# A change to a kernel

A Trainium2 kernel in raw Bass. Each change is traced through the code before it is run; then its result is given, and at the end why.

## The inputs

From the reference program:

~~~python
D_MODEL = 1024
BATCH = 1
SEQ = 1024
DEPTH = 1
D_CONV = 512
CONV_K = 3
N_HEADS = 8
HEAD_DIM = 64
D_ATTN = N_HEADS * HEAD_DIM
N_IDX_HEADS = 8
IDX_DIM = 64
TOPK_MAX = 256
Q_BLOCK = 128
N_BUCKETS = 32
MAX_EXACT = 16
MAX_DISTANCE = 128
D_FF = -(-8 * D_MODEL // (3 * 256)) * 256
EPS = 1e-6
PROJ_SIZES = (
    D_CONV, D_CONV, D_CONV,
    D_ATTN, HEAD_DIM, HEAD_DIM,
    N_IDX_HEADS * IDX_DIM, IDX_DIM,
    N_IDX_HEADS,
    D_MODEL, D_MODEL,
)
N_PROJ = int(sum(PROJ_SIZES))
PROJ_SPLITS = [int(v) for v in np.cumsum(PROJ_SIZES)[:-1]]
DEPTH_2 = 2
N_A = DEPTH_2 // 2
N_B = DEPTH_2 - N_A
EXPAND = 2
A_WIDTH = EXPAND * D_MODEL
POOL_WINDOWS = (2, 4, 8, 16)
N_POOL_GROUPS = len(POOL_WINDOWS)
GROUP_WIDTH = A_WIDTH // N_POOL_GROUPS
N_HEADS_2 = D_MODEL // HEAD_DIM
N_KV_HEADS = max(1, N_HEADS_2 // 8)
GQA_GROUPS = N_HEADS_2 // N_KV_HEADS
B_WIDTH = N_HEADS_2 * HEAD_DIM
WINDOW = 128
BLOCK = 128
NEG_INF = -1e30
_drawn_inputs = setup_inputs
def setup_inputs(seed=0):
    out = dict(first_inputs(seed))
    for name, value in second_inputs(seed + 1).items():
        if name != "x":
            out[name + "_2"] = value
    return out
def setup_inputs(seed=0):
    import zlib
    import numpy as np
    out = dict(_drawn_inputs(seed))
    spreads = {}
    factors = {'b_gate': 8.0,
     'g_ffn': 4.18,
     'g_final': 2.687,
     'norm_g_2': 4.14,
     'ada_b_2': 3.817,
     'a_scale_2': 3.036,
     'kv_norm_g_2': 8.0,
     'kv_ada_b_2': 8.0,
     'b_sinks_2': 37.023,
     'rel_bias_2': 3.197}
    for name, (base, spread) in spreads.items():
        noise = np.random.default_rng([zlib.crc32(name.encode()), seed]).standard_normal(out[name].shape)
        drawn = base * np.exp(spread * noise) if base else spread * noise
        out[name] = __import__('jax').numpy.asarray(drawn.astype(out[name].dtype))
    for name, factor in factors.items():
        out[name] = (out[name] * factor).astype(out[name].dtype)
    return out
~~~

## The kernel

This version passes the check below. Parts that the changes do not touch are left out, as marked.

~~~python
from contextlib import ExitStack
import numpy as np
import concourse.bass as bass
from concourse import mybir
F32 = mybir.dt.float32
FR = mybir.dt.float32r
ALU = mybir.AluOpType
ACT = mybir.ActivationFunctionType
AXX = mybir.AxisListType.X
S = 1024
NT = 8
DFF = 2816
# ... lines 13 to 15 left out
NEG = -1.0e30
# ... lines 17 to 19 left out
V_GMIX, V_GFFN, V_GFIN, V_NORM, V_ADAB, V_KVG, V_KVB, V_SCALE, V_GATE, V_CONV, V_C, V_FIN2 = (
    0, 8, 16, 24, 40, 88, 96, 112, 128, 144, 156, 164)
V_ALL = 172
class Tok:
    __slots__ = ("eng", "idx", "sem", "val", "needed")
    def __init__(self, eng=None, idx=None, sem=None, val=None):
        self.eng, self.idx, self.sem, self.val, self.needed = eng, idx, sem, val, False
class Later:
    def matmul(self, *a, **k):
        return lambda e: e.matmul(*a, **k)
    def transpose(self, *a, **k):
        return lambda e: e.transpose(*a, **k)
    def activation(self, *a, **k):
        return lambda e: e.activation(*a, **k)
    def tensor_tensor(self, *a, **k):
        return lambda e: e.tensor_tensor(*a, **k)
    def scalar_tensor_tensor(self, *a, **k):
        return lambda e: e.scalar_tensor_tensor(*a, **k)
    def tensor_scalar(self, *a, **k):
        return lambda e: e.tensor_scalar(*a, **k)
    def tensor_copy(self, *a, **k):
        return lambda e: e.tensor_copy(*a, **k)
    def reciprocal(self, *a, **k):
        return lambda e: e.reciprocal(*a, **k)
    def memset(self, *a, **k):
        return lambda e: e.memset(*a, **k)
    def affine_select(self, *a, **k):
        return lambda e: e.affine_select(*a, **k)
    def max(self, *a, **k):
        return lambda e: e.max(*a, **k)
    def match_replace(self, *a, **k):
        return lambda e: e.match_replace(*a, **k)
    def tensor_tensor_reduce(self, *a, **k):
        return lambda e: e.tensor_tensor_reduce(*a, **k)
    def tensor_reduce(self, *a, **k):
        return lambda e: e.tensor_reduce(*a, **k)
LATER = Later()
class Queues:
# ... lines 58 to 60 left out
    def op(self, eng, fn, *after):
        fn = fn(LATER)
        t = Tok(eng, len(self.q[eng]))
        self.q[eng].append((fn, flat(after), t, None))
        return t
    def load(self, out, in_, sem, *after, eng="sp"):
        self.dma[sem] = self.dma.get(sem, 0) + 16
        t = Tok(sem=sem, val=self.dma[sem])
        self.q[eng].append((lambda e: e.dma_start(out, in_), flat(after), t, sem))
        return t
    def last(self, *engs):
        return [self.q[e][-1][2] for e in engs if self.q[e]]
    def emit(self, nc, ctx):
# ... lines 74 to 79 left out
        for e, q in self.q.items():
            n = 0
            for _, _, t, sem in q:
                if sem is None and t.needed:
# ... lines 84 to 87 left out
        def run(e, name):
            seen = {}
            for fn, after, t, sem in self.q[name]:
# ... lines 91 to 95 left out
                if sem is not None:
# ... lines 97 to 106 left out
        def _(e):
            run(e, "pe")
        @block.scalar
        def _(e):
            run(e, "act")
        @block.vector
        def _(e):
            run(e, "dve")
        @block.gpsimd
        def _(e):
# ... lines 117 to 127 left out
class Slot:
    def __init__(self, t, name):
        self.t, self.name, self.free = t, name, []
class Ring:
    def __init__(self, slots):
        self.slots, self.n = slots, 0
    def take(self):
        s = self.slots[self.n % len(self.slots)]
        self.n += 1
        return s
class Net:
    def __init__(self, nc, A, out, consts, plan, mem):
        self.nc, self.A, self.out, self.C, self.plan, self.mem = nc, A, out, consts, plan, mem
        self.Q = Queues()
        self.units = []
        self.n_dma = self.n_split = 0
# ... lines 144 to 149 stand in the diff
            self.mem[key] = self.nc.alloc_sbuf_tensor_at(
                name, [parts, cols], dt, offset=BASE + tile * T + off)
        return self.mem[key]
    def main(self, name, i, dt=F32, cols=S, off=0):
        return self.at(name, MAIN + i, cols, dt, off)
    def dram(self, name, shape):
        if name not in self.mem:
            self.mem[name] = self.nc.dram_tensor(name, shape, F32)
        return self.mem[name].ap()
    def setup(self):
        self.raw = [Slot(self.at(f"raw{i}", i), f"raw{i}") for i in range(3)]
        self.wh = [Slot(self.at(f"wh{i}", 3 + i, dt=FR), f"wh{i}") for i in range(3)]
        self.wl = [Slot(self.at(f"wl{i}", 6 + i, dt=FR), f"wl{i}") for i in range(3)]
        self.tmp = Ring([Slot(self.at(f"tmp{i}", 10 + i), f"tmp{i}") for i in range(5)])
        if "ps" not in self.mem:
            self.mem["ps"] = [self.nc.alloc_psum_tensor(f"ps{i}", [128, S], F32) for i in range(4)]
        self.ps = Ring([Slot(t, f"ps{i}") for i, t in enumerate(self.mem["ps"])])
# ... lines 167 to 171 left out
        self.ident = small("ident", 128)
        self.ones = small("ones", 128)
        self.flip = small("flip", 128)
        self.vec = small("vec", V_ALL)
        self.mod = small("mod", 64)
        self.gs = small("gs", 24)
        self.iw = small("iw", 64)
        self.cact = small("cact", 8)
        self.r8 = small("r8", 16)
        self.eps = small("eps", 1)
        self.st = small("st", 128)
        self.m8 = small("m8", 16)
        self.sk = small("sk", 16)
        self.invc = small("invc", 16 * 4)
        assert o[0] <= T, o[0]
        self.oneh = self.at("oneh", 51, 384, parts=32)
# ... lines 188 to 203 stand in the diff
        v, h, lo = raw.t[:, 0:cols], wh.t[:, 0:cols], wl.t[:, 0:cols]
        a = self.Q.op("act", lambda e: e.activation(h, v, ACT.Copy), self.loaded[j], wh.free)
        eng = self.lo_eng
# ... lines 207 to 230 stand in the diff
        return [(lambda t: t[:, 0:nk * n].rearrange("p (k n) -> p k n", k=nk), src)]
    def gemm(self, unit, nk, n, acts, col0=0, m=128):
        wh, wl, toks = unit
        ps = self.ps.take()
        WH = wh.t[:, 0:nk * n].rearrange("p (k n) -> p k n", k=nk)
        WL = wl.t[:, 0:nk * n].rearrange("p (k n) -> p k n", k=nk)
        first = list(toks) + list(ps.free)
        ps.free = []
        for k in range(nk):
            hi, lo, atok = acts[k]
            wk, lk = WH[:, k, col0:col0 + m], WL[:, k, col0:col0 + m]
            seq = [(wk, hi, 0), (wk, hi, 1), (wk, lo, 0), (wk, lo, 1), (lk, hi, 0), (lk, hi, 1)]
            for i, (w, a, h) in enumerate(seq):
                o, r = ps.t[0:m, h * 512:h * 512 + 512], a[:, h * 512:h * 512 + 512]
                t = self.Q.op("pe", lambda e, o=o, w=w, r=r, s=(k == 0 and i < 2), z=(k == nk - 1 and i >= 4):
# ... lines 246 to 252 stand in the diff
                      a, after, free)
        return [a, b]
    def split_ps(self, src, hi, lo, *after, scale=1.0, free=()):
        a = self.Q.op("act", lambda e: e.activation(hi, src, ACT.Copy, scale=scale), after, free)
        b = self.Q.op("dve", lambda e: e.scalar_tensor_tensor(
            out=lo, in0=src, scalar=scale, in1=hi.bitcast(F32), op0=ALU.mult, op1=ALU.subtract), a, free)
        return [a, b]
    def prods(self, o, L, R, first, last, after):
        seq = [(L[0], R[0]), (L[0], R[1]), (L[1], R[0])]
        for i, (a, b) in enumerate(seq):
            t = self.Q.op("pe", lambda e, a=a, b=b, s=(first and i == 0), z=(last and i == 2):
                          e.matmul(o, a, b, start=s, stop=z), after if i == 0 else None)
        return t
    def rstd(self, X, xtok):
        Q = self.Q
# ... lines 268 to 282 left out
        ps = self.ps.take()
# ... lines 284 to 287 left out
        ps.free = []
        a = Q.op("act", lambda e: e.activation(self.r8[:, 0:8], ps.t[:, 0:8], ACT.Sqrt,
                                               bias=self.eps[:, 0:1], scale=1.0 / S), m, Q.last("dve"))
        r = Q.op("dve", lambda e: e.reciprocal(self.r8[:, 8:16], self.r8[:, 0:8]), a)
        ps.free = [a]
# ... lines 293 to 304 left out
        rb.free = []
        acc.free, dg.free = [m], [m2]
        return rb, m2
    def scaled(self, X, xtok, rb, rtok, g, hi, lo, free, shift=None):
        Q, toks = self.Q, []
        for j in range(NT):
            s = self.tmp.take()
            a = Q.op("dve", lambda e, j=j, s=s: e.scalar_tensor_tensor(
                out=s.t[:, :], in0=X[j][:, :], scalar=g(j), in1=rb.t[:, :], op0=ALU.mult, op1=ALU.mult),
                xtok[j], rtok, s.free)
            if shift is not None:
                a2 = Q.op("act", lambda e, j=j, s=s: e.activation(s.t[:, :], s.t[:, :], ACT.Identity,
# ... lines 317 to 323 stand in the diff
        return toks
    def acts(self, hi, lo, toks):
        return [(h, l, t) for h, l, t in zip(hi, lo, toks)]
    def build(self):
        Q, A = self.Q, self.A
        self.loaded, self.ready, self.n_w = {}, {}, 0
        self.setup()
        C = self.C
        c0 = [Q.load(self.ident[:, :], C["ident"], "c"), Q.load(self.flip[:, :], C["flip"], "c"), Q.load(self.oneh[:, :], C["oneh"], "c"),
              Q.load(self.rel[:, 0:8], A["rel_bias"], "c"), Q.load(self.rel[:, 8:24], A["rel_bias_2"], "c"),
# ... lines 334 to 339 left out
        for name, r in rows:
# ... lines 341 to 348 left out
            src = flatv.rearrange("(r p) -> r p", p=128)
# ... lines 350 to 358 left out
        X = [self.main(f"xt{j}", 16 + j) for j in range(NT)]
# ... lines 360 to 362 left out
        ps = self.ps.take()
# ... lines 364 to 366 left out
        vv = Q.op("dve", lambda e: e.tensor_copy(self.vec[:, :], ps.t[:, 0:V_ALL]), tv)
        ps.free = [vv]
        va.free = vb.free = [tv]
        vec = lambda base: (lambda j: self.vec[:, base + j:base + j + 1])
        ca = Q.op("act", lambda e: e.activation(self.cact[:, :], self.vec[:, V_C:V_C + 8], ACT.Silu), vv)
        ps = self.ps.take()
# ... lines 373 to 375 left out
        ps.free = [t]
# ... lines 377 to 380 left out
        hi = [self.main(f"ah{j}", j, FR) for j in range(NT)]
        lo = [self.main(f"al{j}", 8 + j, FR) for j in range(NT)]
# ... lines 383 to 385 left out
        qh = [self.main(f"qh{j}", 16 + j, FR) for j in range(4)]
        ql = [self.main(f"ql{j}", 20 + j, FR) for j in range(4)]
        KE, KO, LE, LO = (self.main(f"kp{i}", 24 + i, FR) for i in range(4))
# ... lines 389 to 392 left out
        ps, t = self.gemm(u, 8, 72, h, m=72)
        t = Q.op("act", lambda e, ps=ps: e.activation(kt[0:72, :], ps.t[0:72, :], ACT.Copy), t, dead)
        ps.free = [t]
        ktt = self.k_pads(kt, kt2, (KE, LE, KO, LO), [t, zz], "swap0", [])
        ps = self.ps.take()
# ... lines 398 to 405 left out
        ps.free = [t]
        iwt = t
        qt = []
# ... lines 409 to 414 left out
        smt = {}
# ... lines 416 to 419 left out
        SM = [SMt[:, off[b]:off[b + 1]] for b in range(NT)]
# ... lines 421 to 457 left out
        for j in range(4):
# ... lines 459 to 481 left out
            t2 = Q.op("act", lambda e, ps=ps, x3=x3: e.activation(x3.t[:, :], ps.t[:, :], ACT.Copy), t, x3.free)
# ... lines 483 to 489 left out
        for j in range(16):
# ... lines 491 to 493 left out
            t = Q.op("act", lambda e, ps=ps, g=g, j=j: e.activation(g.t[:, :], ps.t[:, :], ACT.Sigmoid,
                                                                   bias=vec(V_GATE)(j)), t, g.free, vv)
# ... lines 496 to 499 left out
        ps, t = self.gemm(u, 8, 128, h)
        t = Q.op("act", lambda e, ps=ps: e.activation(kt[:, :], ps.t[:, :], ACT.Copy), t, ktt)
        ps.free = [t]
        kvt = t
        ktt = self.k_pads(kt, kt2, (KE, LE, KO, LO), [t], "swap1", index_done)
        qt = []
        for j in range(4):
            u = self.unit(self.w8(W, C_Q + 128 * j))
            ps, t = self.gemm(u, 8, 128, h)
            s = self.tmp.take()
            t = Q.op("act", lambda e, ps=ps, s=s: e.activation(s.t[:, :], ps.t[:, :], ACT.Copy), t, s.free)
            ps.free = [t]
            t = self.split(s.t[:, :], qh[j][:, :], ql[j][:, :], t, free=index_done)
# ... lines 513 to 530 stand in the diff
        oh = [self.main(f"oh{j}", 8 + j, FR) for j in range(4)]
        ol = [self.main(f"ol{j}", 12 + j, FR) for j in range(4)]
        zz = self.zero_v([(VE, 64), (VLE, 64), (VO, 0), (VLO, 0)], projected)
# ... lines 534 to 601 stand in the diff
        ctk = []
        for j in range(4):
            s = self.tmp.take()
            t = Q.load(s.t[:, :], cv[j * 128:j * 128 + 128, :], "ld_" + s.name, s.free, cvt[j])
            t = self.split(s.t[:, :], ch[j][:, :], cl[j][:, :], t, free=attended)
            s.free = t
            ctk.append(t)
        mtile = [24 + j for j in range(12)] + [0, 1, 2, 3]
        mh = [self.main(f"mh{j}", mtile[j], FR) for j in range(8)]
# ... lines 611 to 613 left out
        for j in range(8):
# ... lines 615 to 621 left out
            t2 = Q.load(s2.t[:, :], gd_[1024 + j * 128:1024 + j * 128 + 128, :], "ld_" + s2.name, s2.free, gt[8 + j])
            t = Q.op("dve", lambda e, s=s, ya=ya: e.tensor_tensor(s.t[:, :], ya.t[:, :], s.t[:, :], ALU.mult), t, ta)
            ya.free = [t]
            t2 = Q.op("dve", lambda e, s2=s2, yb=yb: e.tensor_tensor(s2.t[:, :], yb.t[:, :], s2.t[:, :], ALU.mult), t2, tb)
# ... lines 626 to 634 left out
        X = [self.main(f"X{j}", 8 + j) for j in range(NT)]
# ... lines 636 to 645 left out
        hi = [self.main(f"bh{j}", 16 + j, FR) for j in range(NT)]
        lo = [self.main(f"bl{j}", 24 + j, FR) for j in range(NT)]
        gtile = [32, 33, 34, 35, 0, 1, 2, 3, 4, 5, 6, 7]
        self.G = Ring([Slot((self.main(f"gh{i}", gtile[i], FR), self.main(f"gl{i}", gtile[6 + i], FR)), f"g{i}")
                       for i in range(6)])
        rb, rtok = self.rstd(X, xtok)
        done = Q.last("pe")
        for s in self.G.slots:
# ... lines 654 to 659 stand in the diff
        for gi, gn in enumerate(groups):
            tiles = []
            for i in range(gn):
                f = base + i
                u = self.unit(self.w8(A["w_ffn_gate"][0], 128 * f))
                pg, tg = self.gemm(u, 8, 128, h)
                u = self.unit(self.w8(A["w_ffn_up"][0], 128 * f))
                pu, tu = self.gemm(u, 8, 128, h)
                tiles.append(self.glu(pg, tg, pu, tu))
                if i == 0 and pend is not None:
                    self.down(pend, A["w_ffn_down"][0], X, xtok)
# ... lines 671 to 676 stand in the diff
                out=X[j][:, :], in0=X[j][:, :], scalar=vec(V_GFIN)(j), in1=rb.t[:, :], op0=ALU.mult, op1=ALU.mult),
                xtok[j], rtok)]
        rb.free = xtok[7]
        rb, rtok = self.rstd(X, xtok)
        gs = lambda i: (lambda j: self.gs[:, 8 * i + j:8 * i + j + 1])
        md = lambda c: (lambda j: self.mod[:, c + j:c + j + 1])
        htok = self.scaled(X, xtok, rb, rtok, gs(0), hi, lo, Q.last("pe"), shift=md(0))
        h = self.acts(hi, lo, htok)
        Wi = A["a_w_in_2"][0]
        pend = None
        for g in range(4):
            pt = []
# ... lines 689 to 696 left out
            def gated(i, py, ty, pz, tz):
# ... lines 698 to 700 left out
                sc = vec(V_SCALE)(4 * g + i)
# ... lines 702 to 733 left out
        ps, t = self.gemm(u, 8, 128, h)
        t1 = Q.op("act", lambda e, ps=ps: e.activation(kx0[0:64, :], ps.t[0:64, :], ACT.Copy), t, pooled_done)
        t1 = Q.op("act", lambda e, ps=ps: e.activation(kx1[64:128, :], ps.t[64:128, :], ACT.Copy), t, pooled_done)
        ps.free = [t1]
# ... lines 738 to 740 left out
        ps, t = self.gemm(u, 8, 128, h)
        vtt = Q.op("act", lambda e, ps=ps: e.activation(vt_[:, :], ps.t[:, :], ACT.Copy), t, pooled_done)
        ps.free = [vtt]
# ... lines 744 to 748 left out
        qd = self.dram("qd", [2048, S])
        qdt = []
# ... lines 751 to 761 left out
        qz_done = [Q.last("pe", "dve", "act"), xst, htok]
        KP = [self.main(f"k2p{i}", 16 + i, FR) for i in range(4)]
        VP = [self.main(f"v2p{i}", 20 + i, FR) for i in range(4)]
        T2 = self.main("t2", 24, cols=2048)
        ptb = [(self.main(f"p2h{i}", 26 + i, FR), self.main(f"p2l{i}", 28 + i, FR)) for i in range(2)]
        ptf = [qz_done, qz_done]
        qtile = [30, 31, 35, 0]
        qb = [(self.main(f"q2h{i}", qtile[i], FR), self.main(f"q2l{i}", qtile[2 + i], FR)) for i in range(2)]
        qf = [qz_done, qz_done]
        otile = [5, 1, 2, 3, 6, 7, 8, 9, 10, 11, 12, 13, 14, 15, 32, 4]
        oh = [self.main(f"o2h{j}", otile[j], FR) for j in range(8)]
        ol = [self.main(f"o2l{j}", otile[8 + j], FR) for j in range(8)]
# ... lines 774 to 784 stand in the diff
                    sl = slice(half, half + 64)
                    kpt += self.split(kx[sl, :], H[sl, :], Lw[sl, :], kxt, zz, free=prev, eng="dve")
# ... lines 787 to 878 stand in the diff
        for j in range(8):
            u = self.unit(self.w8(A["b_w_out_2"][0], 128 * j))
            ps, t = self.gemm(u, 8, 128, self.acts(oh, ol, ott))
            xl = Q.load(X[j][:, :], xs[j * 128:j * 128 + 128, :], f"xs{j}", att_done, xst[j])
            t = Q.op("dve", lambda e, ps=ps, j=j: e.scalar_tensor_tensor(
                out=X[j][:, :], in0=ps.t[:, :], scalar=md(40)(j), in1=X[j][:, :], op0=ALU.mult, op1=ALU.add), t, xl)
            ps.free = [t]
            xtok.append([t])
# ... lines 887 to 891 left out
        rb.free = xtok[7]
        for i in range(NT):
            ps = self.ps.take()
            for j in range(NT):
                t = Q.op("pe", lambda e, i=i, j=j, ps=ps: e.transpose(
                    ps.t[:, j * 128:j * 128 + 128], X[j][:, i * 128:i * 128 + 128], self.ident[:, :]), xtok[j], ps.free)
            ps.free = []
            s = self.tmp.take()
            t = Q.op("act" if i % 2 else "dve", (lambda e, s=s, ps=ps: e.activation(s.t[:, :], ps.t[:, :], ACT.Copy)) if i % 2 else
# ... lines 901 to 906 stand in the diff
            ps = self.ps.take()
            for i in range(NT):
                t = self.Q.op("pe", lambda e, i=i, j=j, ps=ps: e.transpose(
                    ps.t[:, i * 128:i * 128 + 128], xn[i][0][:, j * 128:j * 128 + 128], self.ident[:, :]),
                    xn[i][1], ps.free, self.ctok)
            a = self.Q.op("act", lambda e, j=j, ps=ps: e.activation(X[j][:, :], ps.t[:, :], ACT.Copy), t, free)
            ps.free = [a]
            toks.append([a])
# ... lines 915 to 922 left out
    def k_pads(self, kt, kt2, pads, after, sem, free):
        KE, LE, KO, LO = pads
        d = self.Q.load(kt2[64:128, :], kt[0:64, :], sem, after)
# ... lines 926 to 928 left out
    def v_pads(self, src, pads, row, n, after):
        VE, VLE, VO, VLO = pads
        ps = self.ps.take()
# ... lines 932 to 936 left out
        for H, L, c in ((VE, VLE, 0), (VO, VLO, 64)):
# ... lines 938 to 942 left out
        ps.free = [t]
        return out
    def table(self, Tt, gd, h0, sem, after):
        Q = self.Q
        src = bass.AP(gd.tensor, gd.offset + h0 * 384, [[1, 128], [384, 8], [1, 256]])
        t = Q.load(Tt[:, :].rearrange("p (h c) -> p h c", h=8), src, sem, after)
# ... lines 949 to 960 left out
    def logits(self, q, K, b, Wd, after):
        ps = self.ps.take()
        c = slice(b * 128, b * 128 + 128)
        for s0 in range(0, Wd, 512):
            s1 = min(s0 + 512, Wd)
            t = self.prods(ps.t[:, s0:s1], (q[0][:, c], q[1][:, c]), (K[0][:, s0:s1], K[1][:, s0:s1]),
                           True, True, [after, ps.free])
        ps.free = []
        return ps, t
    def glu(self, pg, tg, pu, tu):
        Q = self.Q
        s = self.tmp.take()
        a = Q.op("act", lambda e: e.activation(s.t[:, :], pg.t[:, :], ACT.Silu), tg, s.free)
        pg.free = [a]
        a = Q.op("dve", lambda e: e.tensor_tensor(s.t[:, :], s.t[:, :], pu.t[:, :], ALU.mult), a, tu)
        pu.free = [a]
        g = self.G.take()
        t = self.split(s.t[:, :], g.t[0][:, :], g.t[1][:, :], a, free=g.free)
        s.free = t
        return g, t
    def pooled(self, ps, t, g):
        Q, w = self.Q, 2 << g
        u, a, b = self.tmp.take(), self.tmp.take(), self.tmp.take()
        tu = Q.op("act", lambda e: e.activation(u.t[:, :], ps.t[:, :], ACT.Copy), t, u.free)
        ps.free = [tu]
        src, t = u, tu
# ... lines 987 to 998 left out
        gs = self.G.take()
        t2 = self.split(u.t[:, :], gs.t[0][:, :], gs.t[1][:, :], t, free=gs.free)
        u.free, a.free, b.free = t2, [t], [t]
# ... lines 1002 to 1020 left out
        for g, _ in tiles:
# ... lines 1022 to 1043 left out
def kernel(**inputs):
# ... lines 1045 to 1047 left out
    arrays, A, C = {}, {}, {}
# ... lines 1049 to 1051 left out
        A[name] = nc.dram_tensor(f"in_{name}", a.shape, F32, kind="ExternalInput").ap()
    for name, a in constants().items():
        arrays[f"c_{name}"] = a
        C[name] = nc.dram_tensor(f"c_{name}", a.shape, F32, kind="ExternalInput").ap()
# ... lines 1056 to 1059 left out
~~~

## The check

Each version is built for the chip and then run in the instruction-level simulator with its race detector on. The run must end, and the outputs must be finite and agree with the reference within bounds. A version can fail by a data race, a semaphore race, a deadlock, NaN or inf, wrong values, a read of memory that it has not written, or a refusal by the build. The simulator fills memory that was never written with NaN and refuses most reads of bytes that still belong to an earlier tile.

## Change 1, to the kernel above

~~~diff
--- before.py
+++ after.py
@@ -144,6 +144,7 @@
         self.split_no = 0
         self.lo_eng = "pool"
         self.ahead = 3
+        self.ada_n = None
     def at(self, name, tile, cols=S, dt=F32, off=0, parts=128):
         key = (name, tile, dt)
         if key not in self.mem:
@@ -188,16 +189,14 @@
         self.rel = self.at("rel", 51, 24, off=1536, parts=32)
         self.gb = self.at("gbias", 51, 384, off=2048, parts=32)
     def issue_dma(self, j):
-        parts, kind, _ = self.plan[j]
+        parts, _ = self.plan[j]
         slot = self.raw[j % 3]
         for view, src in parts:
             t = self.Q.load(view(slot.t), src, f"raw{j % 3}", slot.free)
         slot.free = []
         self.loaded[j] = t
     def issue_split(self, j):
-        parts, kind, cols = self.plan[j]
-        if kind == "raw":
-            return
+        _, cols = self.plan[j]
         raw = self.raw[j % 3]
         wh, wl = self.wh[self.n_w % 3], self.wl[self.n_w % 3]
         self.n_w += 1
@@ -207,24 +206,21 @@
         b = self.Q.op(eng, lambda e: e.tensor_tensor(lo, v, h.bitcast(F32), ALU.subtract), a, wl.free)
         wh.free, wl.free, raw.free = [], [], [a, b]
         self.ready[j] = (wh, wl, [a, b])
-    def unit(self, parts, kind="split", cols=S):
-        self.units.append((parts, kind, cols))
+    def unit(self, parts, cols=S):
+        self.units.append((parts, cols))
         i = len(self.units) - 1
         if self.plan is None:
-            return (self.wh[0], self.wl[0], []) if kind == "split" else (self.raw[0], [])
+            return self.wh[0], self.wl[0], []
         while self.n_split < min(i + self.ahead, len(self.plan)) or self.n_dma < min(i + 4, len(self.plan)):
             if self.n_dma < len(self.plan) and self.n_dma < self.n_split + 3:
-                if not (self.plan[self.n_dma - 3][1] == "raw" and self.n_dma - 3 >= i) or self.n_dma < 3:
-                    self.issue_dma(self.n_dma)
-                    self.n_dma += 1
-                    continue
+                self.issue_dma(self.n_dma)
+                self.n_dma += 1
+                continue
             if self.n_split < min(i + self.ahead, self.n_dma):
                 self.issue_split(self.n_split)
                 self.n_split += 1
                 continue
             break
-        if kind == "raw":
-            return self.raw[i % 3], [self.loaded[i]]
         return self.ready[i]
     def w8(self, w, c0, n=128, k0=0, nk=8):
         src = w[k0:k0 + nk * 128, c0:c0 + n].rearrange("(k p) n -> p k n", p=128)
@@ -246,7 +242,38 @@
                               e.matmul(o, w, r, start=s, stop=z), first, atok if i == 0 else None)
                 first = []
         wh.free = wl.free = [t]
+        if self.ada_n is not None and self.ada_n < 64:
+            self.ada_step()
         return ps, t
+    def ada_start(self, bufs, free, ready):
+        self.ada = [Slot(t, f"ada{i}") for i, t in enumerate(bufs)]
+        for s in self.ada:
+            s.free = free
+        self.ada_n, self.ada_ready, self.adal = 0, ready, []
+        for c in range(len(bufs)):
+            self.ada_load(c)
+    def ada_load(self, c):
+        A = self.A
+        w, col = ((A["ada_w_2"][0], c), (A["ada_w_2"][1], c - 24), (A["kv_ada_w_2"], c - 48))[min(c // 24, 2)]
+        s = self.ada[c % len(self.ada)]
+        (view, src), = self.w8(w, 128 * col)
+        self.adal.append(self.Q.load(view(s.t), src, s.name, s.free))
+    def ada_step(self):
+        c = self.ada_n
+        self.ada_n += 1
+        s = self.ada[c % len(self.ada)]
+        ps = self.ps.take()
+        for k in range(8):
+            t = self.Q.op("pe", lambda e: e.matmul(
+                ps.t[:, 0:1], s.t[:, k * 128:k * 128 + 128], self.cact[:, k:k + 1], start=(k == 0), stop=(k == 7)),
+                self.adal[c], ps.free, self.ada_ready)
+        bias = self.vec[:, V_ADAB + c:V_ADAB + c + 1] if c < 48 else self.vec[:, V_KVB + c - 48:V_KVB + c - 47]
+        self.adat = self.Q.op("act", lambda e: e.activation(
+            self.mod[:, c:c + 1], ps.t[:, 0:1], ACT.Identity, bias=bias), t)
+        ps.free = [self.adat]
+        s.free = [t]
+        if c + len(self.ada) < 64:
+            self.ada_load(c + len(self.ada))
     def split(self, src, hi, lo, *after, free=(), eng=None):
         a = self.Q.op("act", lambda e: e.activation(hi, src, ACT.Copy), after, free)
         b = self.Q.op(eng or self.lo_eng, lambda e: e.tensor_tensor(lo, src, hi.bitcast(F32), ALU.subtract),
@@ -317,7 +344,7 @@
                                                                   bias=shift(j)), a)
             else:
                 a2 = a
-            t = self.split(s.t[:, :], hi[j][:, :], lo[j][:, :], a2, free=free)
+            t = self.split(s.t[:, :], hi[j][:, :], lo[j][:, :], a2, free=free, eng="pool" if j % 2 else "dve")
             s.free = t
             toks.append(t)
         rb.free = [a]
@@ -513,18 +540,6 @@
             s.free = t
             qt.append(t)
         projected = Q.last("pe")
-        mp = self.ps.take()
-        col = 0
-        for w, n in ((A["ada_w_2"][0], 24), (A["ada_w_2"][1], 24), (A["kv_ada_w_2"], 16)):
-            for c in range(n):
-                r, rt = self.unit(self.w8(w, 128 * c), kind="raw")
-                for k in range(8):
-                    mt = Q.op("pe", lambda e, r=r, k=k, col=col: e.matmul(
-                        mp.t[:, col:col + 1], r.t[:, k * 128:k * 128 + 128], self.cact[:, k:k + 1],
-                        start=(k == 0), stop=(k == 7)), rt, mp.free, ca)
-                mp.free = []
-                r.free = [mt]
-                col += 1
         VE, VO, VLE, VLO = (self.main(f"vp{i}", i, FR) for i in range(4))
         ptb = [(self.main(f"pth{i}", 4 + i, FR), self.main(f"ptl{i}", 6 + i, FR)) for i in range(2)]
         ptf = [projected, projected]
@@ -534,68 +549,84 @@
         vt = self.v_pads(kt, (VE, VLE, VO, VLO), 64, 64, [kvt, zz])
         T1 = self.main("t1", 34, cols=2048)
         t1t = self.table(T1, gd, 0, "t1", [gst, ktt, vt])
-        mt2 = Q.op("dve", lambda e: e.tensor_tensor(self.mod[:, 0:48], mp.t[:, 0:48], self.vec[:, V_ADAB:V_ADAB + 48],
-                                                    ALU.add), mt, vv)
-        mt2 = Q.op("dve", lambda e: e.tensor_tensor(self.mod[:, 48:64], mp.t[:, 48:64], self.vec[:, V_KVB:V_KVB + 16], ALU.add), mt2)
-        mp.free = [mt2]
-        for i, (sc, gv) in enumerate(((8, V_NORM), (32, V_NORM + 8), (56, V_KVG))):
-            gst_ = Q.op("dve", lambda e, i=i, sc=sc, gv=gv: e.scalar_tensor_tensor(
-                out=self.gs[:, 8 * i:8 * i + 8], in0=self.mod[:, sc:sc + 8], scalar=1.0,
-                in1=self.vec[:, gv:gv + 8], op0=ALU.add, op1=ALU.mult), mt2)
-        self.modtok = [mt2, gst_]
         ott = [[] for _ in range(4)]
-        n = 0
-        for b in range(NT):
+        t1s = []
+        for hd in range(8):
+            t1s.append(Q.op("dve", lambda e: e.tensor_scalar(
+                T1[:, hd * 256:hd * 256 + 256], T1[:, hd * 256:hd * 256 + 256], T1[:, hd * 256:hd * 256 + 1],
+                None, ALU.subtract), t1t))
+        items = [(b, hd) for b in range(NT) for hd in range(8)]
+        st = {}
+        def score(n):
+            b, hd = items[n]
             Wd = (b + 1) * 128
-            for j in range(4):
-                pts = []
-                for odd in range(2):
-                    hd = 2 * j + odd
-                    K = (KO, LO) if odd else (KE, LE)
-                    ps, t = self.logits((qh[j], ql[j]), K, b, Wd, [qt[j], ktt])
-                    L = self.tmp.take()
-                    t1 = T1[:, hd * 256:hd * 256 + 256]
-                    near = min(Wd, 256)
-                    t = Q.op("dve", lambda e, ps=ps, L=L, Wd=Wd, near=near, t1=t1: e.scalar_tensor_tensor(
-                        out=L.t[:, Wd - near:Wd], in0=ps.t[:, Wd - near:Wd], scalar=0.125, in1=t1[:, 256 - near:256],
-                        op0=ALU.mult, op1=ALU.add), t, L.free, t1t)
-                    if Wd > near:
-                        t = Q.op("dve", lambda e, ps=ps, L=L, Wd=Wd, near=near, t1=t1: e.tensor_scalar(
-                            L.t[:, 0:Wd - near], ps.t[:, 0:Wd - near], 0.125, t1[:, 0:1], ALU.mult, ALU.add))
-                    ps.free = [t]
-                    c = (n % 8) * 4
-                    n += 1
-                    mx, nm, sm, rs = (self.st[:, c + i:c + i + 1] for i in range(4))
-                    t = Q.op("dve", lambda e, b=b, L=L, Wd=Wd, mx=mx: e.tensor_tensor_reduce(
-                        L.t[:, 0:Wd], L.t[:, 0:Wd], SM[b], 1.0, -3.0e38, ALU.add, ALU.max, mx), t, smt[b])
-                    t = Q.op("dve", lambda e, mx=mx, nm=nm: e.tensor_scalar(nm, mx, -1.0, None, ALU.mult), t)
-                    t = Q.op("act", lambda e, L=L, Wd=Wd, nm=nm, sm=sm: e.activation(
-                        L.t[:, 0:Wd], L.t[:, 0:Wd], ACT.Exp, bias=nm, accum_out=sm), t)
-                    t = Q.op("dve", lambda e, rs=rs, sm=sm: e.reciprocal(rs, sm), t)
-                    t = Q.op("dve", lambda e, rs=rs, L=L, Wd=Wd: e.tensor_scalar(
-                        L.t[:, 0:Wd], L.t[:, 0:Wd], rs, None, ALU.mult), t)
-                    ps = self.ps.take()
-                    for i in range(b + 1):
-                        t = Q.op("pe", lambda e, i=i, ps=ps, L=L: e.transpose(
-                            ps.t[:, i * 128:i * 128 + 128], L.t[:, i * 128:i * 128 + 128], self.ident[:, :]), t, ps.free)
-                    L.free = [t]
-                    PH, PL = ptb[odd]
-                    t = self.split_ps(ps.t[:, 0:Wd], PH[:, 0:Wd], PL[:, 0:Wd], t, free=ptf[odd])
-                    ps.free = t[1:]
-                    pts.append((PH, PL, t))
-                po = self.ps.take()
-                for odd in range(2):
-                    V = (VO, VLO) if odd else (VE, VLE)
-                    PH, PL, pt = pts[odd]
-                    for i in range(b + 1):
-                        c = slice(i * 128, i * 128 + 128)
-                        t = self.prods(po.t[:, 0:128], (V[0][:, c], V[1][:, c]), (PH[:, c], PL[:, c]),
-                                       odd == 0 and i == 0, odd == 1 and i == b, [pt, po.free, vt])
-                    ptf[odd] = [t]
-                c = slice(b * 128, b * 128 + 128)
-                t = self.split_ps(po.t[:, 0:128], oh[j][:, c], ol[j][:, c], t, free=projected)
-                po.free = t[1:]
-                ott[j] += t
+            K = (KO, LO) if hd % 2 else (KE, LE)
+            j = hd // 2
+            st[n] = self.logits((qh[j], ql[j]), K, b, Wd, [qt[j], ktt])
+        def top(n):
+            b, hd = items[n]
+            Wd = (b + 1) * 128
+            ps, t = st[n]
+            L = self.tmp.take()
+            near = min(Wd, 256)
+            far = Wd - near
+            mf, mx, nm, sm, rs = (self.st[:, (n % 8) * 8 + i:(n % 8) * 8 + i + 1] for i in range(5))
+            if far:
+                f = Q.op("dve", lambda e: e.tensor_tensor_reduce(
+                    L.t[:, 0:far], ps.t[:, 0:far], SM[b][:, 0:far], 0.125, -3.0e38, ALU.add, ALU.max, mf),
+                    t, L.free, smt[b])
+            t = Q.op("dve", lambda e: e.scalar_tensor_tensor(
+                out=L.t[:, far:Wd], in0=ps.t[:, far:Wd], scalar=0.125,
+                in1=T1[:, hd * 256 + 256 - near:hd * 256 + 256], op0=ALU.mult, op1=ALU.add), t, L.free, t1s[hd])
+            ps.free = [t]
+            t = Q.op("dve", lambda e: e.tensor_tensor_reduce(
+                L.t[:, far:Wd], L.t[:, far:Wd], SM[b][:, far:Wd], 1.0, mf if far else -3.0e38,
+                ALU.add, ALU.max, mx), t, smt[b], [f] if far else None)
+            t = Q.op("dve", lambda e: e.tensor_scalar(nm, mx, -1.0, None, ALU.mult), t)
+            t = Q.op("act", lambda e: e.activation(L.t[:, 0:Wd], L.t[:, 0:Wd], ACT.Exp, bias=nm, accum_out=sm), t)
+            st[n] = (L, t, sm, rs)
+        def norm(n):
+            b, hd = items[n]
+            Wd = (b + 1) * 128
+            L, t, sm, rs = st[n]
+            t = Q.op("dve", lambda e: e.reciprocal(rs, sm), t)
+            t = Q.op("act", lambda e: e.activation(L.t[:, 0:Wd], L.t[:, 0:Wd], ACT.Copy, scale=rs), t)
+            st[n] = (L, t)
+        def turn(n):
+            b, hd = items[n]
+            L, t = st[n]
+            ps = self.ps.take()
+            for i in range(b + 1):
+                t = Q.op("pe", lambda e: e.transpose(
+                    ps.t[:, i * 128:i * 128 + 128], L.t[:, i * 128:i * 128 + 128], self.ident[:, :]), t, ps.free)
+            L.free = [t]
+            st[n] = (ps, t)
+        def turned(n):
+            b, hd = items[n]
+            Wd = (b + 1) * 128
+            ps, t = st[n]
+            PH, PL = ptb[hd % 2]
+            t = self.split_ps(ps.t[:, 0:Wd], PH[:, 0:Wd], PL[:, 0:Wd], t, free=ptf[hd % 2])
+            ps.free = t[1:]
+            st[n] = (PH, PL, t)
+        def values(n):
+            b, hd = items[n]
+            if hd % 2 == 0:
+                return
+            po = self.ps.take()
+            for odd in range(2):
+                V = (VO, VLO) if odd else (VE, VLE)
+                PH, PL, pt = st[n - 1 + odd]
+                for i in range(b + 1):
+                    c = slice(i * 128, i * 128 + 128)
+                    t = self.prods(po.t[:, 0:128], (V[0][:, c], V[1][:, c]), (PH[:, c], PL[:, c]),
+                                   odd == 0 and i == 0, odd == 1 and i == b, [pt, po.free, vt])
+                ptf[odd] = [t]
+            c, j = slice(b * 128, b * 128 + 128), hd // 2
+            t = self.split_ps(po.t[:, 0:128], oh[j][:, c], ol[j][:, c], t, free=projected)
+            po.free = t[1:]
+            ott[j] += t
+        self.pipeline(len(items), [(0, score), (3, values), (2, turn), (2, turned), (1, norm), (0, top)])
         attended = Q.last("pe", "dve", "act")
         ch = [self.main(f"ch{j}", 16 + j, FR) for j in range(4)]
         cl = [self.main(f"cl{j}", 20 + j, FR) for j in range(4)]
@@ -654,6 +685,8 @@
             s.free = done
         htok = self.scaled(X, xtok, rb, rtok, vec(V_GFFN), hi, lo, done)
         h = self.acts(hi, lo, htok)
+        self.G.slots = self.G.slots[0:5]
+        self.ada_start([self.main("ada0", 3), self.main("ada1", 7)], done, [ca, vv])
         groups = [4, 4, 4, 4, 4, 2]
         base = 0
         pend = None
@@ -671,6 +704,19 @@
             pend = (base * 128, tiles)
             base += gn
         self.down(pend, A["w_ffn_down"][0], X, xtok)
+        while self.ada_n < 64:
+            self.ada_step()
+        self.ada_n = None
+        for i, (sc, gv) in enumerate(((8, V_NORM), (32, V_NORM + 8), (56, V_KVG))):
+            gst_ = Q.op("dve", lambda e, i=i, sc=sc, gv=gv: e.scalar_tensor_tensor(
+                out=self.gs[:, 8 * i:8 * i + 8], in0=self.mod[:, sc:sc + 8], scalar=1.0,
+                in1=self.vec[:, gv:gv + 8], op0=ALU.add, op1=ALU.mult), self.adat)
+        self.modtok = [self.adat, gst_]
+        last = Q.last("pe")
+        self.G = Ring([Slot((self.main(f"gh{i}", gtile[i], FR), self.main(f"gl{i}", gtile[6 + i], FR)), f"g{i}")
+                       for i in range(6)])
+        for s in self.G.slots:
+            s.free = last
         rb, rtok = self.rstd(X, xtok)
         for j in range(8):
             xtok[j] = [Q.op("dve", lambda e, j=j, rb=rb: e.scalar_tensor_tensor(
@@ -774,11 +820,16 @@
         ott = [[] for _ in range(8)]
         zz = self.zero_pads([(KP[0], 64), (KP[1], 64), (KP[2], 0), (KP[3], 0)], qz_done)
         zv = self.zero_v([(VP[0], 64), (VP[1], 64), (VP[2], 0), (VP[3], 0)], qz_done)
-        n = 0
         prev = qz_done
-        for j in range(8):
+        items = [(j, hb, odd) for j in range(8) for hb in range(2) for odd in range(2)]
+        st, heads, pads = {}, {}, {}
+        def begin(n):
+            j, hb, odd = items[n]
+            if hb or odd:
+                return
             kvh = j // 4
             if j % 4 == 0:
+                prev = qz_done + Q.last("pe", "dve")
                 kx, kxt = ((kx0, [k0t, t1]), (kx1, [k1t, t1]))[kvh]
                 kpt = []
                 for half, (H, Lw) in ((0, (KP[0], KP[1])), (64, (KP[2], KP[3]))):
@@ -787,92 +838,118 @@
                 vpt = self.v_pads(vt_, VP, 64 * kvh, 128, [vtt, zv, prev])
                 t2t = self.table(T2, gd, 8 + 8 * kvh, f"t2{kvh}", [gst, prev])
                 T2v = T2[:, :].rearrange("p (h c) -> p h c", h=8)
-                t2t = Q.op("pool", lambda e, T2v=T2v: e.affine_select(
+                t2t = Q.op("pool", lambda e: e.affine_select(
                     out=T2v, in_=T2v, compare_op=ALU.is_ge, fill=NEG, base=128,
                     pattern=[[0, 8], [-1, 256]], channel_multiplier=1), t2t)
-                t2t = Q.op("pool", lambda e, T2v=T2v: e.affine_select(
+                t2t = Q.op("pool", lambda e: e.affine_select(
                     out=T2v, in_=T2v, compare_op=ALU.is_gt, fill=NEG, base=0,
                     pattern=[[0, 8], [1, 256]], channel_multiplier=-1), t2t)
+                pads[kvh] = (kpt, vpt, t2t)
             s = self.tmp.take()
             t = Q.load(s.t[:, :], qd[j * 128:j * 128 + 128, :], "ld_" + s.name, s.free, qdt[j])
             QH, QL = qb[j % 2]
             qt = self.split(s.t[:, :], QH[:, :], QL[:, :], t, free=qf[j % 2])
             s.free = qt
-            z = self.tmp.take()
-            zt = Q.load(z.t[:, :], qd[1024 + j * 128:1024 + j * 128 + 128, :], "ld_" + z.name, z.free, qdt[8 + j])
-            po = None
-            for hb in range(2):
-                pts = []
-                for odd in range(2):
-                    hl = (2 * j + odd) % 8
-                    K = (KP[2], KP[3]) if odd else (KP[0], KP[1])
-                    ps = self.ps.take()
-                    for i in range(4):
-                        blk = 4 * hb + i
-                        c = slice(blk * 128, blk * 128 + 128)
-                        if blk == 0:
-                            for w in range(2):
-                                t = self.prods(ps.t[:, w * 128:w * 128 + 128], (QH[:, c], QL[:, c]),
-                                               (K[0][:, 0:128], K[1][:, 0:128]), True, True, [qt, kpt, ps.free])
-                        else:
-                            k_ = slice(blk * 128 - 128, blk * 128 + 128)
-                            t = self.prods(ps.t[:, i * 256:i * 256 + 256], (QH[:, c], QL[:, c]),
-                                           (K[0][:, k_], K[1][:, k_]), True, True, [qt, kpt, ps.free])
-                    L = self.tmp.take()
-                    if L is z:
-                        L = self.tmp.take()
-                    L3 = L.t[:, :].rearrange("p (b c) -> p b c", b=4)
-                    t = Q.op("dve", lambda e, ps=ps, L3=L3, hl=hl: e.tensor_tensor(
-                        L3, ps.t[:, :].rearrange("p (b c) -> p b c", b=4),
-                        T2[:, hl * 256:hl * 256 + 256].unsqueeze(1).to_broadcast([128, 4, 256]), ALU.add), t, L.free, t2t)
-                    ps.free = [t]
-                    if hb == 0:
-                        t = Q.op("dve", lambda e, L=L: e.memset(L.t[:, 0:128], NEG), t)
-                    c = (n % 4) * 32
-                    n += 1
-                    mx, mm, sm, es, dn, rd = (self.st[:, c + 4 * i:c + 4 * i + 4] for i in range(6))
-                    sk = self.sk[:, 2 * j + odd:2 * j + odd + 1]
-                    t = Q.op("dve", lambda e, L3=L3, mx=mx: e.tensor_reduce(mx, L3, AXX, ALU.max), t)
-                    t = Q.op("dve", lambda e, mx=mx, mm=mm, sk=sk: e.tensor_scalar(mm, mx, sk, None, ALU.max), t)
-                    t2 = Q.op("dve", lambda e, mm=mm, es=es, sk=sk: e.tensor_scalar(es, mm, -1.0, sk, ALU.mult, ALU.add), t)
-                    t2 = Q.op("act", lambda e, es=es: e.activation(es, es, ACT.Exp), t2)
-                    t = Q.op("pool", lambda e, L3=L3, mm=mm: e.tensor_tensor(
-                        L3, L3, mm.unsqueeze(2).to_broadcast([128, 4, 256]), ALU.subtract), t)
-                    t = Q.op("act", lambda e, L=L: e.activation(L.t[:, :], L.t[:, :], ACT.Exp), t)
-                    t = Q.op("dve", lambda e, L3=L3, sm=sm: e.tensor_reduce(sm, L3, AXX, ALU.add), t)
-                    t = Q.op("dve", lambda e, sm=sm, es=es, dn=dn: e.tensor_tensor(dn, sm, es, ALU.add), t, t2)
-                    t = Q.op("dve", lambda e, dn=dn, rd=rd: e.reciprocal(rd, dn), t)
-                    t = Q.op("pool", lambda e, L3=L3, rd=rd: e.tensor_tensor(
-                        L3, L3, rd.unsqueeze(2).to_broadcast([128, 4, 256]), ALU.mult), t)
-                    ps = self.ps.take()
-                    for i in range(8):
-                        t = Q.op("pe", lambda e, i=i, ps=ps, L=L: e.transpose(
-                            ps.t[:, i * 128:i * 128 + 128], L.t[:, i * 128:i * 128 + 128], self.ident[:, :]), t, ps.free)
-                    L.free = [t]
-                    PH, PL = ptb[odd]
-                    t = self.split_ps(ps.t[:, :], PH[:, :], PL[:, :], t, free=ptf[odd])
-                    ps.free = t[1:]
-                    pts.append((PH, PL, t))
-                po = self.ps.take()
-                for i in range(4):
-                    blk = 4 * hb + i
-                    items = [(odd, w) for odd in range(2) for w in range(2) if not (blk == 0 and w == 0)]
-                    for x, (odd, w) in enumerate(items):
-                        V = (VP[2], VP[3]) if odd else (VP[0], VP[1])
-                        PH, PL, pt = pts[odd]
-                        sv = slice((blk - 1 + w) * 128, (blk + w) * 128)
-                        pc = slice(i * 256 + w * 128, i * 256 + w * 128 + 128)
-                        t = self.prods(po.t[:, i * 128:i * 128 + 128], (V[0][:, sv], V[1][:, sv]), (PH[:, pc], PL[:, pc]),
-                                       x == 0, x == len(items) - 1, [pt, po.free, vpt])
-                ptf = [[t], [t]]
-                hs = slice(hb * 512, hb * 512 + 512)
-                t = Q.op("dve", lambda e, z=z, po=po, hs=hs: e.tensor_tensor(z.t[:, hs], z.t[:, hs], po.t[:, 0:512], ALU.mult), t, zt)
-                po.free = [t]
-                t = self.split(z.t[:, hs], oh[j][:, hs], ol[j][:, hs], t, free=[qz_done, kpt if j == 7 else None])
-                ott[j] += t
-            z.free = t
-            qf[j % 2] = Q.last("pe")
-            prev = Q.last("pe", "dve")
+            heads[j] = (QH, QL, qt)
+        def score(n):
+            j, hb, odd = items[n]
+            QH, QL, qt = heads[j]
+            kpt = pads[j // 4][0]
+            K = (KP[2], KP[3]) if odd else (KP[0], KP[1])
+            ps = self.ps.take()
+            for i in range(4):
+                blk = 4 * hb + i
+                c = slice(blk * 128, blk * 128 + 128)
+                lo_ = max(blk - 1, 0)
+                k_ = slice(lo_ * 128, blk * 128 + 128)
+                o = i * 256 + (128 if blk == 0 else 0)
+                t = self.prods(ps.t[:, o:i * 256 + 256], (QH[:, c], QL[:, c]),
+                               (K[0][:, k_], K[1][:, k_]), True, True, [qt, kpt, ps.free])
+            st[n] = (ps, t)
+            if hb and odd:
+                qf[j % 2] = [t]
+        def top(n):
+            j, hb, odd = items[n]
+            ps, t = st[n]
+            hl = (2 * j + odd) % 8
+            L = self.att.take()
+            c = (n % 4) * 32
+            mm, nm, sm, es, rd = (self.st[:, c + 4 * i:c + 4 * i + 4] for i in range(5))
+            sk = self.sk[:, 2 * j + odd:2 * j + odd + 1]
+            if hb == 0:
+                Q.op("pool", lambda e: e.memset(L.t[:, 0:128], 0.0), L.free)
+            for i in range(4):
+                o = i * 256 + (128 if hb == 0 and i == 0 else 0)
+                e_ = i * 256 + 256
+                tt = Q.op("dve", lambda e: e.tensor_tensor_reduce(
+                    L.t[:, o:e_], ps.t[:, o:e_], T2[:, hl * 256 + o - i * 256:hl * 256 + 256], 1.0, sk,
+                    ALU.add, ALU.max, mm[:, i:i + 1]), t, L.free, pads[j // 4][2])
+            ps.free = [tt]
+            t = Q.op("dve", lambda e: e.tensor_scalar(nm, mm, -1.0, None, ALU.mult), tt)
+            for i in range(4):
+                o = i * 256 + (128 if hb == 0 and i == 0 else 0)
+                e_ = i * 256 + 256
+                t2 = Q.op("act", lambda e: e.activation(L.t[:, o:e_], L.t[:, o:e_], ACT.Exp,
+                                                        bias=nm[:, i:i + 1], accum_out=sm[:, i:i + 1]), t)
+            t = Q.op("act", lambda e: e.activation(es, nm, ACT.Exp, bias=sk), t)
+            st[n] = (L, [t2, t], sm, es, rd)
+        def norm(n):
+            L, t, sm, es, rd = st[n]
+            t = Q.op("dve", lambda e: e.tensor_tensor(sm, sm, es, ALU.add), t)
+            t = Q.op("dve", lambda e: e.reciprocal(rd, sm), t)
+            L3 = L.t[:, :].rearrange("p (b c) -> p b c", b=4)
+            t = Q.op("pool", lambda e: e.tensor_tensor(
+                L3, L3, rd.unsqueeze(2).to_broadcast([128, 4, 256]), ALU.mult), t)
+            st[n] = (L, t)
+        def turn(n):
+            L, t = st[n]
+            ps = self.ps.take()
+            for i in range(8):
+                t = Q.op("pe", lambda e: e.transpose(
+                    ps.t[:, i * 128:i * 128 + 128], L.t[:, i * 128:i * 128 + 128], self.ident[:, :]), t, ps.free)
+            L.free = [t]
+            st[n] = (ps, t)
+        def turned(n):
+            odd = items[n][2]
+            ps, t = st[n]
+            PH, PL = ptb[odd]
+            t = self.split_ps(ps.t[:, :], PH[:, :], PL[:, :], t, free=ptf[odd])
+            ps.free = t[1:]
+            st[n] = (PH, PL, t)
+        def values(n):
+            j, hb, odd = items[n]
+            if not odd:
+                return
+            po = self.ps.take()
+            vpt = pads[j // 4][1]
+            for i in range(4):
+                blk = 4 * hb + i
+                terms = [(odd, w) for odd in range(2) for w in range(2) if not (blk == 0 and w == 0)]
+                for x, (odd, w) in enumerate(terms):
+                    V = (VP[2], VP[3]) if odd else (VP[0], VP[1])
+                    PH, PL, pt = st[n - 1 + odd]
+                    sv = slice((blk - 1 + w) * 128, (blk + w) * 128)
+                    pc = slice(i * 256 + w * 128, i * 256 + w * 128 + 128)
+                    t = self.prods(po.t[:, i * 128:i * 128 + 128], (V[0][:, sv], V[1][:, sv]), (PH[:, pc], PL[:, pc]),
+                                   x == 0, x == len(terms) - 1, [pt, po.free, vpt])
+            ptf[0] = ptf[1] = [t]
+            hs = slice(hb * 512, hb * 512 + 512)
+            if hb == 0:
+                z = self.tmp.take()
+                zt = Q.load(z.t[:, :], qd[1024 + j * 128:1024 + j * 128 + 128, :], "ld_" + z.name, z.free, qdt[8 + j])
+                heads["z"] = (z, zt)
+            z, zt = heads["z"]
+            t = Q.op("dve", lambda e: e.tensor_tensor(z.t[:, hs], z.t[:, hs], po.t[:, 0:512], ALU.mult), t, zt)
+            po.free = [t]
+            t = self.split(z.t[:, hs], oh[j][:, hs], ol[j][:, hs], t, free=[qz_done, pads[1][0] if j == 7 else None])
+            ott[j] += t
+            z.free = (z.free if hb else []) + t
+        self.att = Ring(self.tmp.slots[0:3])
+        self.tmp = Ring(self.tmp.slots[3:5])
+        for kv in (0, 4):
+            n0 = 4 * kv
+            self.pipeline(16, [(0, begin), (0, score), (3, values), (2, turn), (2, turned), (1, norm), (0, top)], n0)
+        self.tmp = Ring(self.att.slots + self.tmp.slots)
         att_done = Q.last("pe", "dve", "act", "pool")
         X = [self.main(f"Y{j}", 16 + j) for j in range(NT)]
         xtok = []
@@ -901,6 +978,11 @@
                      (lambda e, s=s, ps=ps: e.tensor_copy(s.t[:, :], ps.t[:, :])), t, s.free)
             ps.free = [t]
             s.free = [Q.load(self.out[0, i * 128:(i + 1) * 128, :], s.t[:, :], "st_" + s.name, t)]
+    def pipeline(self, n, stages, n0=0):
+        for s in range(n + max(lag for lag, _ in stages)):
+            for lag, f in stages:
+                if 0 <= s - lag < n:
+                    f(n0 + s - lag)
     def transposed(self, xn, X, free):
         toks = []
         for j in range(NT):
~~~

### Trace

1. The hunks, in order.
   - `__init__`: adds `ada_n = None`.
   - `issue_dma`, `issue_split`, `unit`: the "raw" kind goes, so `plan` entries become pairs.
   - `gemm`: calls `ada_step`. The new `ada_start`, `ada_load` and `ada_step` use two buffers, semaphores "ada0" and "ada1", PSUM ring slots and `self.mod`.
   - `scaled`: the low split alternates between pool and dve.
   - Old modulation block with `mp` removed.
   - First attention: rewritten as stages over `ps`, `tmp`, `st`, `ptb`, and T1 is shifted in place.
   - FFN: `self.G.slots[0:5]`, with `ada0` at main tile 3 and `ada1` at main tile 7. After it come the leftover steps, `gs`, and a fresh G ring.
   - Second attention: stages, an `att` ring of 3, a `tmp` ring of 2, tables per kv head.
   - `pipeline`: new helper.

2. Late binding. Many new lambdas lack default arguments, e.g. `lambda e: e.matmul(ps.t[:, 0:1], s.t[...k * 128...]`. Could they see the last k? `op` runs `fn = fn(LATER)` at once, and `Later` captures evaluated arguments. The question closes there.

3. Weight pipeline. With every unit split, `self.n_dma < self.n_split + 3` bounds the raw ring. Raw slot j%3 is reloaded only after split j-3 has been issued and has set `raw.free = [a, b]`. The removed condition only protected raw units, and the only printed raw user is removed too.

4. First attention, pipeline order score, values(n-3), turn(n-2), turned(n-2), norm(n-1), top(n).
   - At s=0, score(0) takes one slot and top(0) releases it.
   - At s=2, score(2) and turn(0) each take one slot.
   - At s=4, score(4), values(1) and turn(2) take three of the four slots. Each is released in the same trip by top, values or turned, so no slot is taken again while it has no release token.
   - `ptb`: values(1) runs at s=4 before turned(2), which rewrites `ptb[0]`. `ptf[odd] = [t]` is set by then. At the last trip, s=66, values(63) reads turned(62) and turned(63), with no later writer.
   - L: `tmp` has 5 slots. top(5) reuses slot 0 at s=5, and turn(0) set `L.free` at s=2.
   - `st`: c = (n%8)*8 to c+4, at most column 60 of 128.

5. First attention arithmetic. `T1[:, hd*256+1-1]` is subtracted from the row, so the far bias becomes 0. Row-wise softmax does not change under a constant. Far columns use one `tensor_tensor_reduce` with `0.125`, `ALU.add` and SM, and `mf` seeds the near maximum with `[f]` as a wait. The scalar `T1[:, hd * 256:hd * 256 + 1]` overlaps the output's first element. It is a pointer scalar, which the Trainium skill (VectorE scalar operands page) describes as converted per partition on load. That page does not settle the overlap explicitly, so a small doubt stays.

6. `ada_step` and PSUM. In one FFN tile, the gate gemm takes slot p, ada p+1, the up gemm p+2, ada p+3. The ada slots set `ps.free = [self.adat]`, and `glu` sets `pg.free` and `pu.free`. Four slots suffice for this stretch. Inside `down` the deciding lines are left out.

7. ada values. `self.cact` comes from `ca` and `self.vec` from `vv`, and both are passed as `ready`. Column counts are 24+24+16 = 64: c=0 to 23, 24 to 47, 48 to 63. Biases use `V_ADAB + c` and `V_KVB + c - 48`. `while self.ada_n < 64` completes them before `gs` reads `mod` through `self.adat`. Semaphore "ada0" gets its next increment only after `s.free = [t]`, a matmul that waited for the previous one.

8. ada buffers. Which tiles does the G ring own? `gtile = [32, 33, 34, 35, 0, 1, 2, 3, 4, 5, 6, 7]`, with high at `gtile[i]` and low at `gtile[6+i]`:
   - slot 0: 32 and 2
   - slot 1: 33 and 3
   - slot 2: 34 and 4
   - slot 3: 35 and 5
   - slot 4: 0 and 6
   - slot 5: 1 and 7

   `self.G.slots = self.G.slots[0:5]` gives up slot 5 only, so tiles 1 and 7 become free. The new buffers are `self.main("ada0", 3), self.main("ada1", 7)`. Tile 7 is free, but tile 3 is still `gl1`. `at` places by `offset=BASE + tile * T + off`, so `ada0` and `gl1` are the same bytes. Both are 1024 columns of 4 bytes.

9. Does some wait order the two users anyway? By hand for group 0:
   - `ada_start` loads c=0 into ada0 and c=1 into ada1, waiting only for `done`.
   - i=0: the gate gemm runs `ada_step` c=0, whose end loads c=2 into ada0. The up gemm runs c=1. `glu` takes G slot 0.
   - i=1: the gate gemm runs c=2, which reads ada0 and then loads c=4 into ada0 after that matmul. The up gemm runs c=3. `glu` takes G slot 1.
   - That `glu` calls `self.split(s.t[:, :], g.t[0][:, :], g.t[1][:, :], a, free=g.free)`. The low write into tile 3 waits for the activation, `a` and `g.free`, which is `done`.

   Load c=4 waits for the PE token of c=2 only. The split has no wait on load c=4, and the load has no wait on the split. So a DMA write and an engine write to tile 3 are unordered.

10. Later accesses add to it. At i=2, `ada_step` c=4 reads tile 3 as weights, with waits on `self.adal[c]`, `ps.free` and `ada_ready`. None of these names the split. The load of c=6 then overwrites `gl1` while `down` for group 0, issued after the first tile of group 1, still needs it as a low part. No `s.free` of ada0 includes a down matmul. Values would also be damaged, but the unordered pair comes first and is present on every schedule.

11. Remaining places. The new G ring after the loop starts with `last = Q.last("pe")`. PE has then run all ada matmuls, and every ada load was waited on by one of them. In the second attention, `att` has 3 slots: top(3) reuses slot 0 after turn(0) at s=2. `ptf[0] = ptf[1] = [t]` is set by values before the next turned. z is taken at hb=0 and its `free` is gathered across both halves. The pool memset of `L.t[:, 0:128]` waits `L.free`, and the pool multiply covers the same partitions. `begin` splits Q into `qb[j % 2]` after `qf`, set by score at the last half. `prev` includes pe and dve, and the kv pipelines drain separately. No earlier fault shows here.

12. Weighing. The T1 overlap is a possible doubt only. The overlap of `ada0` with `gl1` at tile 3 is certain: DMA writes and split writes hit the same 4 KiB per partition with no token between them. The race detector should meet it in the FFN. Wrong values would be the form only if the detector missed it. The forecast is a data race in SBUF.

Verdict before the run: it fails with a data race (chance of passing: 3 in 100).

### Result

The version failed with a data race.

~~~text
RaceCondition: Single-core race (core 0)
WRITE(gl1_203) without proper synchronization with prior op WRITE(ada0_212) that updates d_ada0 to 48, but this WRITE only waited on d_ada0 >= 32. The prior op is SDMA packets on HWDGE queue of SP (qSPDynamicHW) engines 0,1,2,3,4,5,6,7,8,9,10,11,12,13,14,15 (#144 on engine 0).
Prior Instruction I-567 :  SP DMACopy wait:S[s_pe]>=557 out=[dt.float32@ada0_212_set:[[1024, 128], [128, 8], [1, 128]]] in=[dt.float32@in_ada_w_2_set+512:[[3072, 128], [393216, 8], [1, 128]]] queue=qSPDynamicHW mode=Copy oob_is_err=True cce_op=AluOpType.bypass single_packet=False ant_dge_precooked=True  update:S[d_ada0]+=16
Current Instruction I-22266 :  PL TensorTensor wait:S[s_dve]>=946 out=[dt.float32r@gl1_203_set:[[1024, 128], [1, 1024]]] in=[dt.float32@tmp2_60_set:[[1024, 128], [1, 1024]], dt.float32@gh1_202_set:[[1024, 128], [1, 1024]]] op=AluOpType.subtract  update:S[s_pool]++1
~~~

## Trying a fix

Steps 8 and 9 found it. `d_ada0` 48 is the third `ada0` load, c=4; the split's write of `gl1` in `glu` is covered only to 32, c=2. Both use main tile 3. The buffer must use tile 1, which dropping slot 5 freed.

~~~diff
--- before.py
+++ after.py
@@ -687,5 +687,5 @@
         h = self.acts(hi, lo, htok)
         self.G.slots = self.G.slots[0:5]
-        self.ada_start([self.main("ada0", 3), self.main("ada1", 7)], done, [ca, vv])
+        self.ada_start([self.main("ada0", 1), self.main("ada1", 7)], done, [ca, vv])
         groups = [4, 4, 4, 4, 4, 2]
         base = 0
~~~

With `ada0` in tile 1 and `ada1` in tile 7, neither buffer meets the ten tiles of the five remaining G slots. Five slots still hold four pending tiles and one new one. The space total is unchanged. The later six-slot ring reuses tiles 1 and 7, but waits for the last PE operation, which follows every ada read. The main risk is a fault in the second attention or in left-out `down` lines that the first race hid; a pass is likelier. Chance of passing: 85 in 100.

The patched version failed with a data race.

~~~text
RaceCondition: Single-core race (core 0)
READ(tmp0_58) without proper synchronization with prior op WRITE(tmp0_58) which is Pool instruction #343, but this READ is only synchronized with Pool instructions through #342.
Prior Instruction I-22879 :  PL Memset wait:S[d_st_tmp0]>=112 out=[dt.float32@tmp0_58_set:[[1024, 128], [1, 128]]] mode=Const constant=0 
Current Instruction I-22881 :  PL TensorTensor wait:S[s_dve]>=1258 out=[dt.float32@tmp0_58_set:[[1024, 128], [1, 1024]]] in=[dt.float32@tmp0_58_set:[[1024, 128], [1, 1024]], dt.float32@st_73_set+16:[[128, 128], [1, 4], [0, 256]]] op=AluOpType.mult  update:S[s_pool]++1
~~~

### A second try, on top of the first

The first fault is gone: the run no longer names `ada0`, and a second race that it hid now shows. In the second attention, `top` with `hb == 0` clears `L.t[:, 0:128]` by a Pool memset, I-22879, Pool instruction #343, and drops its token. The multiply in `norm`, I-22881, reads all 1024 columns of tmp0. It waits only for `s_dve` 1258, the reciprocal, and is synchronized with Pool through #342. The DVE and ACT operations between them skip those columns and wait for nothing of the memset; queue order alone is no completion wait. A repair can carry the memset's token to the multiply. Putting it in `st[n]` makes the add in `norm` wait for it, and the multiply follows through the reciprocal. This is the only printed operation of the change whose token is dropped where a reader needs it.

~~~diff
--- before.py
+++ after.py
@@ -877,6 +877,7 @@
             mm, nm, sm, es, rd = (self.st[:, c + 4 * i:c + 4 * i + 4] for i in range(5))
             sk = self.sk[:, 2 * j + odd:2 * j + odd + 1]
+            cleared = None
             if hb == 0:
-                Q.op("pool", lambda e: e.memset(L.t[:, 0:128], 0.0), L.free)
+                cleared = Q.op("pool", lambda e: e.memset(L.t[:, 0:128], 0.0), L.free)
             for i in range(4):
                 o = i * 256 + (128 if hb == 0 and i == 0 else 0)
@@ -893,5 +894,5 @@
                                                         bias=nm[:, i:i + 1], accum_out=sm[:, i:i + 1]), t)
             t = Q.op("act", lambda e: e.activation(es, nm, ACT.Exp, bias=sk), t)
-            st[n] = (L, [t2, t], sm, es, rd)
+            st[n] = (L, [t2, t, cleared], sm, es, rd)
         def norm(n):
             L, t, sm, es, rd = st[n]
~~~

The add in `norm` now waits for the memset, and the Pool multiply waits for DVE work after that add, so its read of columns 0 to 127 is ordered. No cycle arises: the memset waits only for the slot's previous use. For `hb == 1` the list holds None, which waits already accept elsewhere. The risk is another hidden race later in the attention or at its end; the slot and statistics reuse counts hold, so a pass is likelier. Chance of passing: 84 in 100.

The patched version passed the check.

The run confirms that the memset's token in `st[n]`, with `ada0` in tile 1, satisfies the check; the patched version was not run on a chip. The patch removes both races that the check reported and keeps every part of the change. Its added wait gives up the freedom of the add in `norm` to start before the memset ends. The first try ran the move of `ada0` alone and met the second race; no run tested the memset's token alone. With both in place the check asked for no other mending.

## Why change 1 failed

The first race is decided by a rule from the code and the message: two names over the same bytes need a wait, direct or through other waits, between an SP DMA's write and another engine's access, and neither `s.free = [t]` nor `g.free` gives one here. Before the change no second user of tile 3 existed while the G ring was in use, and raw weights stayed in the raw ring. In tile 1 the bytes belong to `gh5`, out of the ring until it is rebuilt behind `last`.

A chip would be harmed too: the code orders the c=6 load only behind step c=4's matmuls, while the later `down` still needs `gl1`. The Trainium skill (DMA page) gives the completion semaphore as the ordering between a DMA and its dependants. That corruption is not run.

The second race has the rule that a reader on the writer's own engine also needs a wait or an explicit drain that covers the write. Before the change the clearing memset was on DVE, with its token passed to the next operation. Whether a chip would meet this race stays open: both Pool instructions start at the same partition, so the same core serves each partition in both, and the new wait may do no more there than satisfy the check.

The trace in hindsight. The forecast was right about the first fault. Step 8 decided it with the tile table, and step 9 found the exact pair.

Step 11 is wrong to clear the second attention: under this check, equal partitions are not order enough for the Pool memset and multiply. The first try's run reached them and stopped on a race, and the last run passed once the token was carried to `norm`. The trace therefore missed one certain fault under this check.

Step 5's doubt, the pointer scalar overlapping T1's first output element, stands in the patched version too and passed the simulator; for a chip it stays open. Step 6 left the PSUM use inside `down` to omitted lines, and the patched version keeps that use and passed. Step 10's damaged values are not run, since the detector stopped first.

To carry over. When a change shrinks a ring to free memory for new buffers, expand each slot into all its tiles, high and low, and check that the new buffers use only tiles of the slots removed. A tile still in the ring needs a wait, direct or through other waits, between its two users. When an operation moves to another engine, follow its token to every reader and later writer of its bytes, those on the same engine included.
